# A change to a kernel

A Trainium2 kernel in Tile for eight cores. Each change is traced through the code before it is run; then its result is given, and at the end why.

## The inputs

From the reference program:

~~~python
D_MODEL = 1024
BATCH = 1
SEQ = 2048
DEPTH = 1
N_META = 16
D_MIX = D_MODEL
CONV_WIDTH = D_MIX // 4
HG_WIDTH = D_MIX // 2
HG_HEAD_DIM = 128
HG_HEADS = HG_WIDTH // HG_HEAD_DIM
POOL_WIDTH = D_MIX - CONV_WIDTH - HG_WIDTH
POOL_WINDOWS = (2, 4, 8, 16)
POOL_GROUPS = len(POOL_WINDOWS)
POOL_GROUP_DIM = POOL_WIDTH // POOL_GROUPS
SHORT_CONV_K = 3
FFN_CONV_K = 3
D_FF = 2816
CHUNK = 64
D_IN = 3 * CONV_WIDTH + 4 * HG_WIDTH + POOL_WIDTH
ALPHA = (2 * DEPTH) ** 0.25
BETA = (8 * DEPTH) ** -0.25
LN_EPS = 1e-5
RMS_EPS = 1e-6
F_FLOOR = 1e-30
SPLIT_SIZES = (CONV_WIDTH,) * 3 + (HG_WIDTH,) * 4 + (POOL_WIDTH,)
SPLIT_IDX = tuple(int(s) for s in np.cumsum(SPLIT_SIZES)[:-1])
kernel_name = "hymba_conv_hgrn2_pool_deepnorm"
_first_inputs = setup_float32
_narrow_inputs = setup_float32
~~~

The reference program's inputs, by name, type and shape, before any split over the cores:

~~~text
x: bfloat16 [1, 2048, 1024]
meta_tokens: bfloat16 [16, 1024]
hg_lower_bounds: bfloat16 [1, 512]
w_in: bfloat16 [1, 1024, 3072]
w_conv: bfloat16 [1, 256, 3]
w_pool: bfloat16 [1, 4, 64, 64]
pool_scale: bfloat16 [1, 256]
hg_norm_g: bfloat16 [1, 128]
w_o: bfloat16 [1, 1024, 1024]
ln1_g: bfloat16 [1, 1024]
ln1_b: bfloat16 [1, 1024]
w_up: bfloat16 [1, 1024, 5632]
w_ffn_conv: bfloat16 [1, 5632, 3]
b_ffn_conv: bfloat16 [1, 5632]
w_down: bfloat16 [1, 2816, 1024]
ln2_g: bfloat16 [1, 1024]
ln2_b: bfloat16 [1, 1024]
~~~

## The kernel

This version passes the check below. Parts that the changes do not touch are left out, as marked.

~~~python
import numpy as np
import ml_dtypes
import concourse.bass as bass
import concourse.tile as tile
from concourse import mybir
F32 = mybir.dt.float32
BF = mybir.dt.bfloat16
U8 = mybir.dt.uint8
ALU = mybir.AluOpType
ACTF = mybir.ActivationFunctionType
P = 128
HALO = 18
NT = 274
NY = 258
ALPHA = 2.0 ** 0.25
LN_EPS = 1e-5
RMS_EPS = 1e-6
F_FLOOR = 1e-30
WCOLS = 80
def input_shard_spec():
    return {}
def _core_table():
# ... lines 23 to 41 left out
    return t
def _masks():
    s = np.arange(P)[:, None]
    t = np.arange(P)[None, :]
    ms = [(s // 4 == t // 4) & (s <= t), (s // 16 == t // 16) & (s // 4 < t // 4), s // 16 < t // 16]
    m = np.stack(ms, 1).astype(np.uint8)
    return np.repeat(m[:, :, None, :], 4, axis=2)
def _consts():
    c = np.zeros((P, 4, P), np.float32)
    c[:, 0] = np.eye(P)
    c[:, 1] = 1.0
    c[:, 2] = np.eye(P) * ALPHA
    c[:, 3] = 1.0 / 1024
    return c.astype(ml_dtypes.bfloat16)
def _rev(ap):
    dims = [list(d) for d in ap.ap]
    st, n = dims[-1]
    dims[-1] = [-st, n]
    return bass.AP(tensor=ap.tensor, offset=ap.offset + st * (n - 1), ap=dims)
def kernel(tc, ins, outs):
    nc = tc.nc
    out = outs[0]
    PSUM = bass.MemoryType.PSUM
    with (
        nc.allow_low_precision("bf16 compute"),
        tc.tile_pool(name="cst", bufs=1) as cst,
        tc.tile_pool(name="big", bufs=1) as big,
        tc.tile_pool(name="work", bufs=2) as work,
        tc.tile_pool(name="psum", bufs=8, space=PSUM) as psum,
    ):
        def ps(name):
            return psum.tile([P, 512], F32, tag="ps", name=name)
# ... lines 74 to 77 left out
        OFF_B, OFF_C, OFF_D = 49152, 98304, 114688
        x2 = ins["x"][0]
        ct = cst.tile([P, WCOLS], F32, name="ct")
        cb16 = cst.tile([P, 4, P], BF, name="cb16")
        msk = cst.tile([P, 3, 512], U8, name="msk")
        xm = [big.tile([P, 1024], BF, offset=OFF_D + 2048 * i, name=f"xm{i}") for i in range(2)]
        xh = big.tile([HALO, 1024], BF, offset=OFF_D + 4096, name="xh")
        mh = big.tile([16, 1024], BF, offset=OFF_D + 6144, name="mh")
        w_in = ins["w_in"][0].rearrange("(k p) n -> p k n", p=P)
        cols = dict(f=(1280, 512), i=(1792, 512), q=(768, 512), g=(2304, 512),
                    p=(2816, 256), c=(0, 768))
        W = {}
        off = 0
        for nm, (c0, n) in cols.items():
            W[nm] = big.tile([P, 8, n], BF, offset=off, name=f"win_{nm}")
            off += 16 * n
        vecs = cst.tile([63, P], BF, name="vecs")
        fct = cst.tile([46, 384], BF, name="fct")
# ... lines 96 to 100 left out
        nc.sync.dma_start(ct[:], core_d[bass.ds(pid, 1)].rearrange("o p w -> p (o w)"))
        def load_w(nm, k0=0, k1=8):
            c0, n = cols[nm]
            nc.sync.dma_start(W[nm][:, k0:k1, :], w_in[:, k0:k1, c0:c0 + n])
# ... lines 105 to 115 left out
        nc.sync.dma_start(fct[44:46, :], ins["w_conv"][0].rearrange("(j p) t -> j (p t)", p=P))
        load_w("g")
        load_w("p")
        wpb = cst.tile([P, 2, P], BF, name="wpb")
        nc.gpsimd.memset(wpb[:], 0.0)
        ident = cb16[:, 0, :]
        ones = cb16[:, 1, :]
        aident = cb16[:, 2, :]
        mean = cb16[:, 3, :]
        dg = cst.tile([HALO, 36], BF, name="dg")
        nc.vector.tensor_copy(dg[:], ct[0:HALO, 32:68])
        hbig = cst.tile([P, 16], BF, name="hbig")
        nc.vector.tensor_scalar(hbig[:], ct[:, 0:16], -8192.0, 8192.0, ALU.mult, ALU.add)
        zero = cst.tile([P, 1], F32, name="zero")
        nc.vector.memset(zero[:], 0.0)
        epsr = cst.tile([P, 2], F32, name="epsr")
        nc.vector.memset(epsr[:, 0:1], RMS_EPS)
        nc.vector.memset(epsr[:, 1:2], LN_EPS)
        def region(start, end):
            at = [start]
            def alloc(name, shape, dtype):
                n = int(np.prod(shape[1:])) * mybir.dt.size(dtype)
                t = big.tile(shape, dtype, offset=at[0], name=name)
                at[0] += (n + 63) // 64 * 64
                assert at[0] <= end, (name, at[0] - end)
                return t
            return alloc
        dt = region(OFF_D + 8192, OFF_D + 61952)
        late = region(OFF_D, OFF_D + 8192)
        bt = region(OFF_B + 4 * 8192, OFF_C)
        NB = 288
        fg = bt("fg", [P, 4, NB], F32)
        R = bt("R", [P, 4, 272], F32)
# ... lines 149 to 151 left out
        KB = [[dt(f"K{i}", [P, 4, NB], BF) for i in range(4)]]
        KB.append([KB[0][3]] + [dt(f"K4_{i}", [P, 4, NB], BF) for i in range(1, 4)])
        K64 = dt("K64", [P, 4, NB], BF)
        KB.append([KB[1][3], KB[0][1], KB[0][2], K64])
        Q, Q4, Q16, Q64 = [dt(nm, [P, 4, NB], BF) for nm in ("Q", "Q4", "Q16", "Q64")]
# ... lines 157 to 161 left out
        D128 = dt("D128", [P, 4, 2], F32)
        itok = [dt(f"it{c}", [P if c < 2 else 32, 512], BF) for c in range(3)]
        kdT = [dt(f"kdT{c}", [P if c < 2 else 16, 4, P], BF) for c in range(3)]
        ssend = dt("ssend", [P, 520], BF)
        srecv = dt("srecv", [P, 8, 520], BF)
        CH = [(0, 128), (128, 128), (256, 32)]
# ... lines 168 to 177 left out
        def table_set(name, after):
            t = nc.scalar.preload_act_table_set(name)
            for a in after:
                tc.add_manual_dep(t.ins, a.ins.name, nosync, reason="table set follows the last user of the one before")
            return t
        def behind(inst, t):
            tc.add_manual_dep(inst.ins, t.ins.name, nosync, reason="uses the table set")
            return inst
        xT = cst.tile([P, 8, NT], BF, name="xT")
        for T in range(2):
            pt = psum.tile([P, 8, P], BF, tag="ps", name="pt")
            for k in range(8):
                nc.tensor.transpose(pt[:, k, :], xm[T][:, k * P:(k + 1) * P], ident)
            c0 = HALO + T * P
            nc.vector.tensor_copy(xT[:, 0:4, c0:c0 + P], pt[:, 0:4, :])
            nc.scalar.copy(xT[:, 4:8, c0:c0 + P], pt[:, 4:8, :])
# ... lines 194 to 199 left out
        A = [late("A0", [P, 4, NT], BF), late("A1", [P, 4, P + HALO], BF), late("A2", [32, 4, 32], BF)]
        for a in A:
            nc.gpsimd.memset(a[:], 0.0)
        def inproj(w, m):
            t = ps("pin")
            for k in range(8):
                nc.tensor.matmul(t[:, 0:NT], W[w][:, k, m * P:(m + 1) * P], xT[:, k, :], start=(k == 0), stop=(k == 7))
            return t
        K0 = KB[0][0]
        sigs = []
        tf = [ps(f"pf{h}") for h in range(4)]
        for k0 in (0, 4):
            for h in range(4):
# ... lines 213 to 224 left out
        t_silu = table_set("silu_and_others", sigs)
# ... lines 226 to 228 left out
        for c, (c0, n) in enumerate(CH):
# ... lines 230 to 234 left out
        for c in range(3):
            t = psum.tile([P, 4, P], BF, tag="ps", name="ptk")
# ... lines 237 to 246 left out
        with tc.collective(replica_groups=[list(range(8))], shared_outs=[srecv[:]], sems=1) as cc:
            (sem,) = cc.sems
            inc = cc.remote_dma_broadcast_einops(srecv[:], ssend[:], remote_sem=sem, repeat="R p f -> S p R f")
            cc.wait_inc(sem, inc, acquire=[srecv[:]])
            trig = cc.last_trigger
        def later(inst):
            tc.add_manual_dep(inst.ins, trig.ins.name, mybir.DependencyInfo(mybir.DependencyClass.Sync, mybir.DependencyReason.DATA), reason="weights queue behind the exchange")
        c0, n = cols["c"]
        later(nc.sync.dma_start(W["c"][:], w_in[:, :, c0:c0 + n]))
        for g in range(4):
            h = (g % 2) * 64
            later(nc.sync.dma_start(wpb[h:h + 64, g // 2, h:h + 64], ins["w_pool"][0, g]))
        wo = big.tile([P, 8, 1024], BF, offset=OFF_C, name="wo")
        later(nc.sync.dma_start(wo[:], ins["w_o"][0].rearrange("(k p) n -> p k n", p=P)))
        w_up = ins["w_up"][0].rearrange("(k p) (g n) -> p k g n", p=P, g=2)
        WU = {}
        def load_up(c, o):
            WU[c] = big.tile([P, 8, 2, 256], BF, offset=o, name=f"wup{c}")
            for g in range(2):
                later(nc.sync.dma_start(WU[c][:, :, g, :], w_up[:, :, g, 256 * c:256 * c + 256]))
        for c in range(4):
            load_up(c, OFF_B + 8192 * c)
        l2g = cst.tile([P, 1024], BF, name="l2g")
        l2b = cst.tile([P, 1024], BF, name="l2b")
# ... lines 271 to 282 left out
        def ksteps(lev, u, nblk, dec):
            for j in (1, 2, 3):
                s = KB[lev][j - 1]
                d = KB[lev][j]
                if u < 16:
                    sv = s[:].rearrange("p h (n b) -> p (h n) b", b=4 * u)
                    dv = d[:].rearrange("p h (n b) -> p (h n) b", b=4 * u)
                    D_ = dec[:, :, j:j + 1].to_broadcast([P, nblk, j * u])
                    nc.vector.tensor_mul(dv[:, :, 0:j * u], sv[:, :, 0:j * u], D_)
                    nc.scalar.copy(dv[:, :, j * u:j * u + u], KB[lev][0][:].rearrange("p h (n b) -> p (h n) b", b=4 * u)[:, :, j * u:j * u + u])
                else:
                    sv = s[:, :, 0:256].rearrange("p h (n b) -> p h n b", b=4 * u)
                    dv = d[:, :, 0:256].rearrange("p h (n b) -> p h n b", b=4 * u)
                    D_ = dec[:, :, :, j:j + 1].to_broadcast([P, 4, 4, j * u])
                    nc.vector.tensor_mul(dv[:, :, :, 0:j * u], sv[:, :, :, 0:j * u], D_)
                    nc.gpsimd.tensor_copy(dv[:, :, :, j * u:j * u + u], KB[lev][0][:, :, 0:256].rearrange("p h (n b) -> p h n b", b=4 * u)[:, :, :, j * u:j * u + u])
# ... lines 299 to 305 left out
        D16v = D16[:, :, 0:16].rearrange("p h (n b) -> p h n b", b=4)
# ... lines 307 to 310 left out
        D64v = D64[:].rearrange("p h (c two) -> p h c two", two=2)
        nc.vector.tensor_mul(D128[:].unsqueeze(3), D64v[:, :, :, 0:1], D64v[:, :, :, 1:2])
        def evac(lev, c, t, b, t0):
            n = CH[c][1]
            def v(x):
                x = x[:, :, 0:n]
                return x[:, :, t0:n] if b >= n else x.rearrange("p h (m b) -> p h m b", b=b)[:, :, :, t0:b]
            m = msk[0:n, lev, :].rearrange("p (h t) -> p h t", h=4)
            t = t[0:n, 0:4 * n].rearrange("p (h t) -> p h t", h=4)
            nc.vector.copy_predicated(v(A[c][:]), v(m), v(t))
        vt = cst.tile([P, 4, 64], F32, name="vt")
        for c, (c0, n) in enumerate(CH):
            t = ps("pA")
# ... lines 324 to 329 left out
        pv_ = psum.tile([P, 4, 64], BF, tag="ps", name="pv_")
# ... lines 331 to 335 left out
        fcb, l1g, l1b, psc, gno = vt[:, 0, 0:44], vt[:, 0, 44:52], vt[:, 0, 52:60], vt[:, 0, 60:62], vt[:, 0, 62:63]
        def fcw(jj, tp):
            return vt[:, 1 + tp, jj:jj + 1]
        def wcv(m, tp):
            return vt[:, 1 + tp, 44 + m:45 + m]
        Q4v = Q4[:].rearrange("p h (n b) -> p (h n) b", b=16)
        Q16v = Q16[:].rearrange("p h (n b) -> p (h n) b", b=16)
        nc.gpsimd.tensor_copy(Q16v[:, :, 0:4], Q4v[:, :, 0:4])
        nc.vector.tensor_mul(Q16v[:, :, 4:16].rearrange("p n (j b) -> p n j b", b=4), Q4v[:, :, 4:16].rearrange("p n (j b) -> p n j b", b=4),
                             E16[:].unsqueeze(3).to_broadcast([P, 72, 3, 4]))
        gs = late("gs", [P, 4, NY], BF)
        for c, (c0, n) in enumerate(CH):
            t = ps("pA")
            for h in range(4):
                for j in (1, 2, 3):
                    o_ = t[0:n, h * n:(h + 1) * n].rearrange("p (m b) -> p m b", b=16)[:, :, 4 * j:4 * j + 4]
                    r_ = Q4[:, h, c0:c0 + n].rearrange("p (m b) -> p m b", b=16)[:, :, 4 * j:4 * j + 4]
                    nc.tensor.matmul(o_, KB[1][j - 1][:, h, c0:c0 + n], r_, start=True, stop=True)
            evac(1, c, t, 16, 4)
        silus = []
        for h in range(4):
            t = inproj("g", h)
            silus.append(behind(nc.scalar.activation(gs[:, h, :], t[:, 16:NT], ACTF.Silu), t_silu))
        t_ln = table_set("natural_log_exp_and_others", silus)
        pd = []
        for m in range(2):
            t = inproj("p", m)
            v = work.tile([P, NT], F32, name="pv", tag="w", bufs=10)
            nc.scalar.copy(v[:], t[:, 0:NT])
            s = work.tile([P, NT], F32, name="pl_s", tag="w", bufs=10)
            s2 = work.tile([P, NT], F32, name="pl_s2", tag="w", bufs=10)
            nc.gpsimd.tensor_add(s[:, 1:NT], v[:, 1:NT], v[:, 0:NT - 1])
            if m == 0:
                nc.gpsimd.tensor_add(s2[64:128, 3:NT], s[64:128, 3:NT], s[64:128, 1:NT - 2])
                nc.gpsimd.tensor_copy(s2[0:64, 3:NT], s[0:64, 3:NT])
                fin = s2
            else:
                nc.gpsimd.tensor_add(s2[:, 3:NT], s[:, 3:NT], s[:, 1:NT - 2])
                s8 = work.tile([P, NT], F32, name="pl_s8", tag="w", bufs=10)
                nc.gpsimd.tensor_add(s8[:, 7:NT], s2[:, 7:NT], s2[:, 3:NT - 4])
                s16 = work.tile([P, NT], F32, name="pl_s16", tag="w", bufs=10)
                nc.gpsimd.tensor_add(s16[64:128, 16:NT], s8[64:128, 16:NT], s8[64:128, 8:NT - 8])
                nc.gpsimd.tensor_copy(s16[0:64, 16:NT], s8[0:64, 16:NT])
                fin = s16
            d = work.tile([P, NY], BF, name="pl_d", tag="wb", bufs=5)
            nc.vector.scalar_tensor_tensor(d[:], fin[:, 16:NT], ct[:, 70 + m:71 + m], v[:, 16:NT], ALU.mult, ALU.subtract)
            nc.vector.scalar_tensor_tensor(d[:, 0:1], fin[:, 16:17], ct[:, 68 + m:69 + m], v[:, 16:17], ALU.mult, ALU.subtract)
            pd.append(d)
        ksteps(2, 16, 16, D16v)
        nc.gpsimd.tensor_copy(Q64[:, :, 0:256].rearrange("p h (n b) -> p h n b", b=64)[:, :, :, 0:16],
                              Q16[:, :, 0:256].rearrange("p h (n b) -> p h n b", b=64)[:, :, :, 0:16])
        nc.gpsimd.tensor_copy(Q64[:, :, 256:272], Q16[:, :, 256:272])
        for j in (1, 2, 3):
            o_ = Q64[:, :, 0:256].rearrange("p h (n b) -> p h n b", b=64)[:, :, :, 16 * j:16 * j + 16]
            r_ = Q16[:, :, 0:256].rearrange("p h (n b) -> p h n b", b=64)[:, :, :, 16 * j:16 * j + 16]
            nc.vector.tensor_mul(o_, r_, E64[:, :, :, j - 1:j].to_broadcast([P, 4, 4, 16]))
        nc.vector.tensor_mul(Q64[:, :, 272:288], Q16[:, :, 272:288], D16[:, :, 16:17].to_broadcast([P, 4, 16]))
        t = ps("pAc")
        for h in range(4):
            nc.tensor.matmul(t[0:32, h * 32 + 16:h * 32 + 32], KB[2][0][:, h, 256:288], Q16[:, h, 272:288], start=True, stop=True)
        evac(2, 2, t, 128, 16)
        for c in range(2):
            c0 = 128 * c
            t = ps("pA")
            for h in range(4):
                for j in (1, 2, 3):
                    o_ = t[:, h * 128:(h + 1) * 128].rearrange("p (m b) -> p m b", b=64)[:, :, 16 * j:16 * j + 16]
                    r_ = Q16[:, h, c0:c0 + 128].rearrange("p (m b) -> p m b", b=64)[:, :, 16 * j:16 * j + 16]
                    nc.tensor.matmul(o_, KB[2][j - 1][:, h, c0:c0 + 128], r_, start=True, stop=True)
                nc.tensor.matmul(t[:, h * 128 + 64:h * 128 + 80], KB[2][0][:, h, c0:c0 + 128], Q16[:, h, c0 + 64:c0 + 80], start=True, stop=True)
            for h in range(4):
                nc.tensor.matmul(t[0:64, h * 128 + 64:h * 128 + 128], K64[:, h, c0:c0 + 64], Q64[:, h, c0 + 64:c0 + 128], start=True, stop=True, skip_group_check=True)
            evac(2, c, t, 128, 16)
        K64v = K64[:, :, 0:256].rearrange("p h (n b) -> p h n b", b=128)
        Q64v = Q64[:, :, 0:256].rearrange("p h (n b) -> p h n b", b=128)
        nc.vector.tensor_mul(K64v[:, :, :, 0:64], K64v[:, :, :, 0:64], D64v[:, :, :, 1:2].to_broadcast([P, 4, 2, 64]))
        nc.vector.tensor_mul(Q64v[:, :, :, 64:128], Q64v[:, :, :, 64:128], D64v[:, :, :, 0:1].to_broadcast([P, 4, 2, 64]))
        QC = dt("QC", [P, 4, HALO], BF)
        nc.vector.tensor_mul(QC[:], Q64[:, :, 256:NT], D128[:, :, 1:2].to_broadcast([P, 4, HALO]))
        t = ps("pAB")
        tv = t[:].rearrange("p (h t) -> p h t", h=4)
        for h in range(4):
            nc.tensor.matmul(tv[:, h, :], K64[:, h, 0:128], Q64[:, h, 128:256], start=True, stop=True)
        nc.scalar.copy(A[0][:, :, 128:256], tv)
        t = ps("pAC")
        tv = t[:, 0:8 * HALO].rearrange("p (c h t) -> p c h t", c=2, h=4)
        for h in range(4):
            nc.tensor.matmul(tv[:, 0, h, :], K64[:, h, 0:128], QC[:, h, :], start=True, stop=True)
            nc.tensor.matmul(tv[:, 1, h, :], K64[:, h, 128:256], Q64[:, h, 256:NT], start=True, stop=True)
        nc.scalar.copy(A[0][:, :, 256:NT], tv[:, 0])
        nc.scalar.copy(A[1][:, :, 128:146], tv[:, 1])
        nc.vector.tensor_mul(Q64[:, :, 128:256], Q64[:, :, 128:256], D128[:, :, 0:1].to_broadcast([P, 4, 128]))
        nc.vector.tensor_mul(QC[:], QC[:], D128[:, :, 0:1].to_broadcast([P, 4, HALO]))
        wgt = late("wgt", [P, 4, 8], F32)
        dall = late("dall", [P, 4, 8], F32)
        rd = srecv[:, :, 512:520].bitcast(F32).rearrange("p r h -> p h r")
        mk = ct[:, 16:24].unsqueeze(1).to_broadcast([P, 4, 8])
        imk = ct[:, 24:32].unsqueeze(1).to_broadcast([P, 4, 8])
        nc.vector.tensor_mul(dall[:], rd, mk)
        nc.vector.tensor_add(dall[:], dall[:], imk)
        nc.vector.memset(wgt[:, :, 7:8], 1.0)
        for j in range(6, -1, -1):
            nc.vector.tensor_mul(wgt[:, :, j:j + 1], wgt[:, :, j + 1:j + 2], dall[:, :, j + 1:j + 2])
        nc.vector.tensor_mul(wgt[:], wgt[:], mk)
        Sin = late("Sin", [P, 512], BF)
        dgm = dt("dgm", [P, 4, 7, P], BF)
        for h in range(4):
            for j in range(7):
                w_ = wgt[:, h, j:j + 1]
                if h < 2:
                    nc.vector.tensor_scalar(dgm[:, h, j, :], ident, w_, None, ALU.mult)
                elif h == 2:
                    nc.scalar.mul(dgm[:, h, j, :], ident, w_)
                else:
                    nc.gpsimd.tensor_scalar(dgm[:, h, j, :], ident, w_, None, ALU.mult)
        to = [ps(f"po{h}") for h in range(4)]
        for h in range(4):
            t = to[h]
            hs = slice(128 * h, 128 * h + 128)
            nc.tensor.matmul(t[:, 0:NT], itok[0][:, hs], A[0][:, h, :], start=True, stop=False, skip_group_check=True)
            nc.tensor.matmul(t[:, 128:NT], itok[1][:, hs], A[1][:, h, :], start=False, stop=False, skip_group_check=True)
            nc.tensor.matmul(t[:, 256:NT], itok[2][:, hs], A[2][:, h, 0:HALO], start=False, stop=False, skip_group_check=True)
        t = ps("pSin")
        for h in range(4):
            for j in range(7):
                nc.tensor.matmul(t[:, 128 * h:128 * h + 128], dgm[:, h, j, :], srecv[:, j, 128 * h:128 * h + 128], start=(j == 0), stop=(j == 6))
            nc.scalar.copy(Sin[:, 128 * h:128 * h + 128], t[:, 128 * h:128 * h + 128])
        yT = big.tile([P, 8, NY], BF, offset=0, name="yT")
        for h in range(4):
            t = to[h]
            hs = slice(128 * h, 128 * h + 128)
            nc.tensor.matmul(t[:, 0:256], Sin[:, hs], Q64[:, h, 0:256], start=False, stop=False, skip_group_check=True)
            nc.tensor.matmul(t[:, 256:NT], Sin[:, hs], QC[:, h, :], start=False, stop=True, skip_group_check=True)
            sq = work.tile([P, NY], BF, name="sq", tag="wb", bufs=5)
            nc.scalar.activation(sq[:], t[:, 16:NT], ACTF.Square)
            og = work.tile([P, NY], F32, name="og", tag="w", bufs=10)
            nc.vector.tensor_mul(og[:], t[:, 16:NT], gs[:, h, :])
            t2 = ps("pss")
            nc.tensor.matmul(t2[:, 0:NY], ones, sq[:], start=True, stop=True)
            rl = work.tile([P, NY], F32, name="rl", tag="w", bufs=10)
            behind(nc.scalar.activation(rl[:], t2[:, 0:NY], ACTF.Ln, bias=epsr[:, 0:1], scale=1.0 / 128), t_ln)
            behind(nc.scalar.activation(rl[:], rl[:], ACTF.Exp, scale=-0.5), t_ln)
            nc.vector.scalar_tensor_tensor(yT[:, 2 + h, :], og[:], gno, rl[:], ALU.mult, ALU.mult)
        for m in range(2):
            t2 = ps("ppool")
            nc.tensor.matmul(t2[:, 0:NY], wpb[:, m, :], pd[m][:], start=True, stop=True)
            nc.scalar.mul(yT[:, 6 + m, :], t2[:, 0:NY], psc[:, m:m + 1])
        def conv(m):
            tcc = inproj("c", 2 + m)
            cc_s = work.tile([P, NT], F32, name="cc_s", tag="w", bufs=10)
            nc.scalar.copy(cc_s[:], tcc[:, 0:NT])
            tcv = inproj("c", 4 + m)
            pr = work.tile([P, NT], F32, name="pr", tag="w", bufs=10)
            nc.vector.tensor_mul(pr[:], cc_s[:], tcv[:, 0:NT])
            cv = work.tile([P, NY], F32, name="cv", tag="w", bufs=10)
            nc.scalar.mul(cv[:], pr[:, 16:NT], wcv(m, 2))
            nc.vector.scalar_tensor_tensor(cv[:], pr[:, 15:NT - 1], wcv(m, 1), cv[:], ALU.mult, ALU.add)
            nc.vector.scalar_tensor_tensor(cv[:], pr[:, 14:NT - 2], wcv(m, 0), cv[:], ALU.mult, ALU.add)
            tcb = inproj("c", m)
            nc.vector.tensor_mul(yT[:, m, :], cv[:], tcb[:, 16:NT])
        conv(0)
        conv(1)
        for c in (4, 5):
            load_up(c, OFF_B + 8192 * c)
        for c in range(6, 11):
            load_up(c, 8192 * (c - 5))
        HW = NY // 2
        ln = region(OFF_D + 8192, OFF_D + 45056)
        z = ln("z", [P, 8, NY], BF)
        zsq = ln("zsq", [P, 8, NY], BF)
        x1 = big.tile([P, 8, NY], BF, offset=OFF_D + 56320, name="x1")
        KO = (0, 1, 6, 7, 2, 3, 4, 5)
        GRP = ((0, 1, 2), (3, 4, 5), (6, 7))
        tmq = [None, None]
        def mix(H, g):
            cs = slice(H * HW, H * HW + HW)
            fs = GRP[g]
            t = ps("pmix")
            for i_, f in enumerate(fs):
                for n_, k in enumerate(KO):
                    nc.tensor.matmul(t[:, i_ * HW:i_ * HW + HW], wo[:, k, f * P:(f + 1) * P], yT[:, k, cs], start=(n_ == 0), stop=(n_ == 7))
            f0, f1 = fs[0], fs[-1] + 1
            nc.vector.scalar_tensor_tensor(z[:, f0:f1, cs], xT[:, f0:f1, 16 + H * HW:16 + H * HW + HW], ALPHA,
                                           t[:, 0:HW * len(fs)].rearrange("p (f t) -> p f t", t=HW), ALU.mult, ALU.add)
            nc.scalar.activation(zsq[:, f0:f1, cs], z[:, f0:f1, cs], ACTF.Square)
        def stats(H, g):
            cs = slice(H * HW, H * HW + HW)
            if g == 0:
                tmq[H] = (ps("pmu"), ps("psq"))
            tm, tq = tmq[H]
            for f in GRP[g]:
                nc.tensor.matmul(tm[:, 0:HW], mean, z[:, f, cs], start=(f == 0), stop=(f == 7))
                nc.tensor.matmul(tq[:, 0:HW], mean, zsq[:, f, cs], start=(f == 0), stop=(f == 7))
        ND = [[ln(f"zn{H}{g}", [P, 2, HW], F32) for g in range(4)] for H in range(2)]
        lnx = []
        def norm1(H):
            cs = slice(H * HW, H * HW + HW)
            tm, tq = tmq[H]
# ... lines 534 to 542 left out
            return rs
        def apply1(H, rs):
            cs = slice(H * HW, H * HW + HW)
            for g in range(4):
                zn = ND[H][g]
                nc.vector.tensor_mul(zn[:], zn[:], rs[:].unsqueeze(1).to_broadcast([P, 2, HW]))
                for f in (2 * g, 2 * g + 1):
                    if f in (3, 5, 7):
                        nc.gpsimd.tensor_scalar(x1[:, f, cs], zn[:, f - 2 * g, :], l1g[:, f:f + 1], l1b[:, f:f + 1], ALU.mult, ALU.add)
                    else:
                        nc.scalar.activation(x1[:, f, cs], zn[:, f - 2 * g, :], ACTF.Identity, bias=l1b[:, f:f + 1], scale=l1g[:, f:f + 1])
# ... lines 554 to 570 left out
        WD = [big.tile([P, 11, 1024], BF, offset=OFF_D + 22528 * i, name=f"wdn{i}") for i in range(2)]
# ... lines 572 to 574 left out
        act = big.tile([P, 22, 256], BF, offset=OFF_D + 45056, name="act")
        def up_mm(t, j, g, c0, n):
            wt = WU[j // 2]
            o = (j % 2) * P
            for k in range(8):
                nc.tensor.matmul(t[:, c0:c0 + n], wt[:, k, g, o:o + P], x1[:, k, c0:c0 + n], start=(k == 0), stop=(k == 7))
        pre = {}
        silus2 = []
        NPRE = 4
        for H in range(2):
# ... lines 585 to 589 left out
        for j in range(22):
            u = []
            for g in range(2):
# ... lines 593 to 598 left out
                a = work.tile([P, 256], F32, name=f"u{g}", tag="w", bufs=10)
# ... lines 600 to 603 left out
            sl = work.tile([P, 256], F32, name="sl", tag="w", bufs=10)
# ... lines 605 to 607 left out
        for T in range(2):
# ... lines 609 to 615 left out
            st = work.tile([P, 2, 6], F32, name="st")
            for n_ in range(2):
                nc.vector.bn_stats(st[:, n_, :], tt[n_][:])
            mv = work.tile([P, 2], F32, name="mv")
            nc.vector.bn_aggr(mv[:], st[:].rearrange("p a b -> p (a b)"))
            r2 = work.tile([P, 2], F32, name="r2")
# ... lines 622 to 624 left out
            ob = work.tile([P, 1024], BF, name="ob")
# ... lines 626 to 630 left out
            gat = big.tile([P, 8, 1024], BF, offset=OFF_B + 16384 * T, name=f"gat{T}")
# ... lines 632 to 637 left out
~~~

## The check

Each version is built for the chip and then run in the instruction-level simulator with its race detector on. The run must end, and the outputs must be finite and agree with the reference within bounds. A version can fail by a data race, a semaphore race, a deadlock, NaN or inf, wrong values, a read of memory that it has not written, or a refusal by the build. The simulator fills memory that was never written with NaN and refuses most reads of bytes that still belong to an earlier tile. Tile gives a tile its slot at its first write; tiles of one tag take their slots in the order in which the code first writes them, while other ready work may be reordered; a deadlock over slots is found when the kernel is built.

## Change 1, to the kernel above

~~~diff
--- before.py
+++ after.py
@@ -118,6 +118,10 @@
         load_w("p")
         wpb = cst.tile([P, 2, P], BF, name="wpb")
         nc.gpsimd.memset(wpb[:], 0.0)
+        for g in range(4):
+            h = (g % 2) * 64
+            nc.sync.dma_start(wpb[h:h + 64, g // 2, h:h + 64], ins["w_pool"][0, g])
+        load_w("c")
         ident = cb16[:, 0, :]
         ones = cb16[:, 1, :]
         aident = cb16[:, 2, :]
@@ -183,7 +187,14 @@
         def behind(inst, t):
             tc.add_manual_dep(inst.ins, t.ins.name, nosync, reason="uses the table set")
             return inst
+        warm = cst.tile([P, 512], BF, name="warm")
+        nc.vector.memset(warm[:], 1.0)
+        tw = ps("warm")
+        def warmup(n):
+            for _ in range(n):
+                nc.tensor.matmul(tw[:], warm[:, 0:128], warm[:], start=True, stop=True)
         xT = cst.tile([P, 8, NT], BF, name="xT")
+        warmup(8)
         for T in range(2):
             pt = psum.tile([P, 8, P], BF, tag="ps", name="pt")
             for k in range(8):
@@ -205,6 +216,7 @@
             for k in range(8):
                 nc.tensor.matmul(t[:, 0:NT], W[w][:, k, m * P:(m + 1) * P], xT[:, k, :], start=(k == 0), stop=(k == 7))
             return t
+        warmup(3)
         K0 = KB[0][0]
         sigs = []
         tf = [ps(f"pf{h}") for h in range(4)]
@@ -251,11 +263,6 @@
             trig = cc.last_trigger
         def later(inst):
             tc.add_manual_dep(inst.ins, trig.ins.name, mybir.DependencyInfo(mybir.DependencyClass.Sync, mybir.DependencyReason.DATA), reason="weights queue behind the exchange")
-        c0, n = cols["c"]
-        later(nc.sync.dma_start(W["c"][:], w_in[:, :, c0:c0 + n]))
-        for g in range(4):
-            h = (g % 2) * 64
-            later(nc.sync.dma_start(wpb[h:h + 64, g // 2, h:h + 64], ins["w_pool"][0, g]))
         wo = big.tile([P, 8, 1024], BF, offset=OFF_C, name="wo")
         later(nc.sync.dma_start(wo[:], ins["w_o"][0].rearrange("(k p) n -> p k n", p=P)))
         w_up = ins["w_up"][0].rearrange("(k p) (g n) -> p k g n", p=P, g=2)
@@ -343,45 +350,6 @@
         nc.gpsimd.tensor_copy(Q16v[:, :, 0:4], Q4v[:, :, 0:4])
         nc.vector.tensor_mul(Q16v[:, :, 4:16].rearrange("p n (j b) -> p n j b", b=4), Q4v[:, :, 4:16].rearrange("p n (j b) -> p n j b", b=4),
                              E16[:].unsqueeze(3).to_broadcast([P, 72, 3, 4]))
-        gs = late("gs", [P, 4, NY], BF)
-        for c, (c0, n) in enumerate(CH):
-            t = ps("pA")
-            for h in range(4):
-                for j in (1, 2, 3):
-                    o_ = t[0:n, h * n:(h + 1) * n].rearrange("p (m b) -> p m b", b=16)[:, :, 4 * j:4 * j + 4]
-                    r_ = Q4[:, h, c0:c0 + n].rearrange("p (m b) -> p m b", b=16)[:, :, 4 * j:4 * j + 4]
-                    nc.tensor.matmul(o_, KB[1][j - 1][:, h, c0:c0 + n], r_, start=True, stop=True)
-            evac(1, c, t, 16, 4)
-        silus = []
-        for h in range(4):
-            t = inproj("g", h)
-            silus.append(behind(nc.scalar.activation(gs[:, h, :], t[:, 16:NT], ACTF.Silu), t_silu))
-        t_ln = table_set("natural_log_exp_and_others", silus)
-        pd = []
-        for m in range(2):
-            t = inproj("p", m)
-            v = work.tile([P, NT], F32, name="pv", tag="w", bufs=10)
-            nc.scalar.copy(v[:], t[:, 0:NT])
-            s = work.tile([P, NT], F32, name="pl_s", tag="w", bufs=10)
-            s2 = work.tile([P, NT], F32, name="pl_s2", tag="w", bufs=10)
-            nc.gpsimd.tensor_add(s[:, 1:NT], v[:, 1:NT], v[:, 0:NT - 1])
-            if m == 0:
-                nc.gpsimd.tensor_add(s2[64:128, 3:NT], s[64:128, 3:NT], s[64:128, 1:NT - 2])
-                nc.gpsimd.tensor_copy(s2[0:64, 3:NT], s[0:64, 3:NT])
-                fin = s2
-            else:
-                nc.gpsimd.tensor_add(s2[:, 3:NT], s[:, 3:NT], s[:, 1:NT - 2])
-                s8 = work.tile([P, NT], F32, name="pl_s8", tag="w", bufs=10)
-                nc.gpsimd.tensor_add(s8[:, 7:NT], s2[:, 7:NT], s2[:, 3:NT - 4])
-                s16 = work.tile([P, NT], F32, name="pl_s16", tag="w", bufs=10)
-                nc.gpsimd.tensor_add(s16[64:128, 16:NT], s8[64:128, 16:NT], s8[64:128, 8:NT - 8])
-                nc.gpsimd.tensor_copy(s16[0:64, 16:NT], s8[0:64, 16:NT])
-                fin = s16
-            d = work.tile([P, NY], BF, name="pl_d", tag="wb", bufs=5)
-            nc.vector.scalar_tensor_tensor(d[:], fin[:, 16:NT], ct[:, 70 + m:71 + m], v[:, 16:NT], ALU.mult, ALU.subtract)
-            nc.vector.scalar_tensor_tensor(d[:, 0:1], fin[:, 16:17], ct[:, 68 + m:69 + m], v[:, 16:17], ALU.mult, ALU.subtract)
-            pd.append(d)
-        ksteps(2, 16, 16, D16v)
         nc.gpsimd.tensor_copy(Q64[:, :, 0:256].rearrange("p h (n b) -> p h n b", b=64)[:, :, :, 0:16],
                               Q16[:, :, 0:256].rearrange("p h (n b) -> p h n b", b=64)[:, :, :, 0:16])
         nc.gpsimd.tensor_copy(Q64[:, :, 256:272], Q16[:, :, 256:272])
@@ -390,111 +358,199 @@
             r_ = Q16[:, :, 0:256].rearrange("p h (n b) -> p h n b", b=64)[:, :, :, 16 * j:16 * j + 16]
             nc.vector.tensor_mul(o_, r_, E64[:, :, :, j - 1:j].to_broadcast([P, 4, 4, 16]))
         nc.vector.tensor_mul(Q64[:, :, 272:288], Q16[:, :, 272:288], D16[:, :, 16:17].to_broadcast([P, 4, 16]))
-        t = ps("pAc")
-        for h in range(4):
-            nc.tensor.matmul(t[0:32, h * 32 + 16:h * 32 + 32], KB[2][0][:, h, 256:288], Q16[:, h, 272:288], start=True, stop=True)
-        evac(2, 2, t, 128, 16)
-        for c in range(2):
-            c0 = 128 * c
-            t = ps("pA")
-            for h in range(4):
-                for j in (1, 2, 3):
-                    o_ = t[:, h * 128:(h + 1) * 128].rearrange("p (m b) -> p m b", b=64)[:, :, 16 * j:16 * j + 16]
-                    r_ = Q16[:, h, c0:c0 + 128].rearrange("p (m b) -> p m b", b=64)[:, :, 16 * j:16 * j + 16]
-                    nc.tensor.matmul(o_, KB[2][j - 1][:, h, c0:c0 + 128], r_, start=True, stop=True)
-                nc.tensor.matmul(t[:, h * 128 + 64:h * 128 + 80], KB[2][0][:, h, c0:c0 + 128], Q16[:, h, c0 + 64:c0 + 80], start=True, stop=True)
-            for h in range(4):
-                nc.tensor.matmul(t[0:64, h * 128 + 64:h * 128 + 128], K64[:, h, c0:c0 + 64], Q64[:, h, c0 + 64:c0 + 128], start=True, stop=True, skip_group_check=True)
-            evac(2, c, t, 128, 16)
-        K64v = K64[:, :, 0:256].rearrange("p h (n b) -> p h n b", b=128)
-        Q64v = Q64[:, :, 0:256].rearrange("p h (n b) -> p h n b", b=128)
-        nc.vector.tensor_mul(K64v[:, :, :, 0:64], K64v[:, :, :, 0:64], D64v[:, :, :, 1:2].to_broadcast([P, 4, 2, 64]))
-        nc.vector.tensor_mul(Q64v[:, :, :, 64:128], Q64v[:, :, :, 64:128], D64v[:, :, :, 0:1].to_broadcast([P, 4, 2, 64]))
+        yT = big.tile([P, 8, NY], BF, offset=0, name="yT")
+        gs = late("gs", [P, 4, NY], BF)
         QC = dt("QC", [P, 4, HALO], BF)
-        nc.vector.tensor_mul(QC[:], Q64[:, :, 256:NT], D128[:, :, 1:2].to_broadcast([P, 4, HALO]))
-        t = ps("pAB")
-        tv = t[:].rearrange("p (h t) -> p h t", h=4)
-        for h in range(4):
-            nc.tensor.matmul(tv[:, h, :], K64[:, h, 0:128], Q64[:, h, 128:256], start=True, stop=True)
-        nc.scalar.copy(A[0][:, :, 128:256], tv)
-        t = ps("pAC")
-        tv = t[:, 0:8 * HALO].rearrange("p (c h t) -> p c h t", c=2, h=4)
-        for h in range(4):
-            nc.tensor.matmul(tv[:, 0, h, :], K64[:, h, 0:128], QC[:, h, :], start=True, stop=True)
-            nc.tensor.matmul(tv[:, 1, h, :], K64[:, h, 128:256], Q64[:, h, 256:NT], start=True, stop=True)
-        nc.scalar.copy(A[0][:, :, 256:NT], tv[:, 0])
-        nc.scalar.copy(A[1][:, :, 128:146], tv[:, 1])
-        nc.vector.tensor_mul(Q64[:, :, 128:256], Q64[:, :, 128:256], D128[:, :, 0:1].to_broadcast([P, 4, 128]))
-        nc.vector.tensor_mul(QC[:], QC[:], D128[:, :, 0:1].to_broadcast([P, 4, HALO]))
-        wgt = late("wgt", [P, 4, 8], F32)
-        dall = late("dall", [P, 4, 8], F32)
-        rd = srecv[:, :, 512:520].bitcast(F32).rearrange("p r h -> p h r")
-        mk = ct[:, 16:24].unsqueeze(1).to_broadcast([P, 4, 8])
-        imk = ct[:, 24:32].unsqueeze(1).to_broadcast([P, 4, 8])
-        nc.vector.tensor_mul(dall[:], rd, mk)
-        nc.vector.tensor_add(dall[:], dall[:], imk)
-        nc.vector.memset(wgt[:, :, 7:8], 1.0)
-        for j in range(6, -1, -1):
-            nc.vector.tensor_mul(wgt[:, :, j:j + 1], wgt[:, :, j + 1:j + 2], dall[:, :, j + 1:j + 2])
-        nc.vector.tensor_mul(wgt[:], wgt[:], mk)
-        Sin = late("Sin", [P, 512], BF)
-        dgm = dt("dgm", [P, 4, 7, P], BF)
-        for h in range(4):
-            for j in range(7):
-                w_ = wgt[:, h, j:j + 1]
-                if h < 2:
-                    nc.vector.tensor_scalar(dgm[:, h, j, :], ident, w_, None, ALU.mult)
-                elif h == 2:
-                    nc.scalar.mul(dgm[:, h, j, :], ident, w_)
+        QF = dt("QF", [P, 4, 256], BF)
+        QCF = dt("QCF", [P, 4, HALO], BF)
+        K128, Q128 = KB[0][0], Q
+        E = mybir.EngineType
+        with tc.manual_schedule(engines={E.PE, E.DVE, E.Pool}):
+            for c, (c0, n) in enumerate(CH):
+                t = ps("pA")
+                for h in range(4):
+                    for j in (1, 2, 3):
+                        o_ = t[0:n, h * n:(h + 1) * n].rearrange("p (m b) -> p m b", b=16)[:, :, 4 * j:4 * j + 4]
+                        r_ = Q4[:, h, c0:c0 + n].rearrange("p (m b) -> p m b", b=16)[:, :, 4 * j:4 * j + 4]
+                        nc.tensor.matmul(o_, KB[1][j - 1][:, h, c0:c0 + n], r_, start=True, stop=True)
+                evac(1, c, t, 16, 4)
+            ksteps(2, 16, 16, D16v)
+            K64v = K64[:, :, 0:256].rearrange("p h (n b) -> p h n b", b=128)
+            Q64v = Q64[:, :, 0:256].rearrange("p h (n b) -> p h n b", b=128)
+            K128v = K128[:, :, 0:256].rearrange("p h (n b) -> p h n b", b=128)
+            Q128v = Q128[:, :, 0:256].rearrange("p h (n b) -> p h n b", b=128)
+            nc.vector.tensor_mul(K128v[:, :, :, 0:64], K64v[:, :, :, 0:64], D64v[:, :, :, 1:2].to_broadcast([P, 4, 2, 64]))
+            nc.gpsimd.tensor_copy(K128v[:, :, :, 64:128], K64v[:, :, :, 64:128])
+            nc.vector.tensor_mul(Q128v[:, :, :, 64:128], Q64v[:, :, :, 64:128], D64v[:, :, :, 0:1].to_broadcast([P, 4, 2, 64]))
+            nc.gpsimd.tensor_copy(Q128v[:, :, :, 0:64], Q64v[:, :, :, 0:64])
+            nc.vector.tensor_mul(QC[:], Q64[:, :, 256:NT], D128[:, :, 1:2].to_broadcast([P, 4, HALO]))
+            silus = []
+            for h in range(4):
+                t = inproj("g", h)
+                silus.append(behind(nc.scalar.activation(gs[:, h, :], t[:, 16:NT], ACTF.Silu), t_silu))
+            t_ln = table_set("natural_log_exp_and_others", silus)
+            t = ps("pAc")
+            for h in range(4):
+                nc.tensor.matmul(t[0:32, h * 32 + 16:h * 32 + 32], KB[2][0][:, h, 256:288], Q16[:, h, 272:288], start=True, stop=True)
+            evac(2, 2, t, 128, 16)
+            for c in range(2):
+                c0 = 128 * c
+                t = ps("pA")
+                for h in range(4):
+                    for j in (1, 2, 3):
+                        o_ = t[:, h * 128:(h + 1) * 128].rearrange("p (m b) -> p m b", b=64)[:, :, 16 * j:16 * j + 16]
+                        r_ = Q16[:, h, c0:c0 + 128].rearrange("p (m b) -> p m b", b=64)[:, :, 16 * j:16 * j + 16]
+                        nc.tensor.matmul(o_, KB[2][j - 1][:, h, c0:c0 + 128], r_, start=True, stop=True)
+                    nc.tensor.matmul(t[:, h * 128 + 64:h * 128 + 80], KB[2][0][:, h, c0:c0 + 128], Q16[:, h, c0 + 64:c0 + 80], start=True, stop=True)
+                for h in range(4):
+                    nc.tensor.matmul(t[0:64, h * 128 + 64:h * 128 + 128], K64[:, h, c0:c0 + 64], Q64[:, h, c0 + 64:c0 + 128], start=True, stop=True, skip_group_check=True)
+                evac(2, c, t, 128, 16)
+            t = ps("pAB")
+            tv = t[:].rearrange("p (h t) -> p h t", h=4)
+            for h in range(4):
+                nc.tensor.matmul(tv[:, h, :], K128[:, h, 0:128], Q128[:, h, 128:256], start=True, stop=True)
+            nc.scalar.copy(A[0][:, :, 128:256], tv)
+            t = ps("pAC")
+            tv = t[:, 0:8 * HALO].rearrange("p (c h t) -> p c h t", c=2, h=4)
+            for h in range(4):
+                nc.tensor.matmul(tv[:, 0, h, :], K128[:, h, 0:128], QC[:, h, :], start=True, stop=True)
+                nc.tensor.matmul(tv[:, 1, h, :], K128[:, h, 128:256], Q64[:, h, 256:NT], start=True, stop=True)
+            nc.scalar.copy(A[0][:, :, 256:NT], tv[:, 0])
+            nc.scalar.copy(A[1][:, :, 128:146], tv[:, 1])
+            nc.gpsimd.tensor_copy(QF[:, :, 0:128], Q128[:, :, 0:128])
+            nc.vector.tensor_mul(QF[:, :, 128:256], Q128[:, :, 128:256], D128[:, :, 0:1].to_broadcast([P, 4, 128]))
+            nc.vector.tensor_mul(QCF[:], QC[:], D128[:, :, 0:1].to_broadcast([P, 4, HALO]))
+            wgt = late("wgt", [P, 4, 8], F32)
+            dall = late("dall", [P, 4, 8], F32)
+            rd = srecv[:, :, 512:520].bitcast(F32).rearrange("p r h -> p h r")
+            mk = ct[:, 16:24].unsqueeze(1).to_broadcast([P, 4, 8])
+            imk = ct[:, 24:32].unsqueeze(1).to_broadcast([P, 4, 8])
+            nc.vector.memset(wgt[:, :, 7:8], 1.0)
+            nc.vector.tensor_mul(dall[:], rd, mk)
+            nc.vector.tensor_add(dall[:], dall[:], imk)
+            for j in range(6, -1, -1):
+                nc.vector.tensor_mul(wgt[:, :, j:j + 1], wgt[:, :, j + 1:j + 2], dall[:, :, j + 1:j + 2])
+            nc.vector.tensor_mul(wgt[:], wgt[:], mk)
+            Sin = late("Sin", [P, 512], BF)
+            bt2 = region(OFF_B + 4 * 8192, OFF_C)
+            dgm = bt2("dgm", [P, 4, 7, P], BF)
+            for h in (0, 2, 3, 1):
+                for j in range(7):
+                    w_ = wgt[:, h, j:j + 1]
+                    if h < 2:
+                        nc.vector.tensor_scalar(dgm[:, h, j, :], ident, w_, None, ALU.mult)
+                    elif h == 2:
+                        nc.scalar.mul(dgm[:, h, j, :], ident, w_)
+                    else:
+                        nc.gpsimd.tensor_scalar(dgm[:, h, j, :], ident, w_, None, ALU.mult)
+            pvs = []
+            for m in range(2):
+                t = inproj("p", m)
+                v = bt2(f"pv{m}", [P, NT], F32)
+                nc.scalar.copy(v[:], t[:, 0:NT])
+                pvs.append(v)
+            fins = []
+            for m in range(2):
+                v = pvs[m]
+                s = work.tile([P, NT], F32, name="pl_s", tag="w", bufs=10)
+                s2 = bt2("pl_s2", [P, NT], F32) if m == 0 else work.tile([P, NT], F32, name="pl_s2", tag="w", bufs=10)
+                nc.gpsimd.tensor_add(s[:, 1:NT], v[:, 1:NT], v[:, 0:NT - 1])
+                if m == 0:
+                    nc.gpsimd.tensor_add(s2[64:128, 3:NT], s[64:128, 3:NT], s[64:128, 1:NT - 2])
+                    nc.gpsimd.tensor_copy(s2[0:64, 3:NT], s[0:64, 3:NT])
+                    fins.append(s2)
                 else:
-                    nc.gpsimd.tensor_scalar(dgm[:, h, j, :], ident, w_, None, ALU.mult)
-        to = [ps(f"po{h}") for h in range(4)]
-        for h in range(4):
-            t = to[h]
-            hs = slice(128 * h, 128 * h + 128)
-            nc.tensor.matmul(t[:, 0:NT], itok[0][:, hs], A[0][:, h, :], start=True, stop=False, skip_group_check=True)
-            nc.tensor.matmul(t[:, 128:NT], itok[1][:, hs], A[1][:, h, :], start=False, stop=False, skip_group_check=True)
-            nc.tensor.matmul(t[:, 256:NT], itok[2][:, hs], A[2][:, h, 0:HALO], start=False, stop=False, skip_group_check=True)
-        t = ps("pSin")
-        for h in range(4):
-            for j in range(7):
-                nc.tensor.matmul(t[:, 128 * h:128 * h + 128], dgm[:, h, j, :], srecv[:, j, 128 * h:128 * h + 128], start=(j == 0), stop=(j == 6))
-            nc.scalar.copy(Sin[:, 128 * h:128 * h + 128], t[:, 128 * h:128 * h + 128])
-        yT = big.tile([P, 8, NY], BF, offset=0, name="yT")
-        for h in range(4):
-            t = to[h]
-            hs = slice(128 * h, 128 * h + 128)
-            nc.tensor.matmul(t[:, 0:256], Sin[:, hs], Q64[:, h, 0:256], start=False, stop=False, skip_group_check=True)
-            nc.tensor.matmul(t[:, 256:NT], Sin[:, hs], QC[:, h, :], start=False, stop=True, skip_group_check=True)
-            sq = work.tile([P, NY], BF, name="sq", tag="wb", bufs=5)
-            nc.scalar.activation(sq[:], t[:, 16:NT], ACTF.Square)
-            og = work.tile([P, NY], F32, name="og", tag="w", bufs=10)
-            nc.vector.tensor_mul(og[:], t[:, 16:NT], gs[:, h, :])
-            t2 = ps("pss")
-            nc.tensor.matmul(t2[:, 0:NY], ones, sq[:], start=True, stop=True)
-            rl = work.tile([P, NY], F32, name="rl", tag="w", bufs=10)
-            behind(nc.scalar.activation(rl[:], t2[:, 0:NY], ACTF.Ln, bias=epsr[:, 0:1], scale=1.0 / 128), t_ln)
-            behind(nc.scalar.activation(rl[:], rl[:], ACTF.Exp, scale=-0.5), t_ln)
-            nc.vector.scalar_tensor_tensor(yT[:, 2 + h, :], og[:], gno, rl[:], ALU.mult, ALU.mult)
-        for m in range(2):
-            t2 = ps("ppool")
-            nc.tensor.matmul(t2[:, 0:NY], wpb[:, m, :], pd[m][:], start=True, stop=True)
-            nc.scalar.mul(yT[:, 6 + m, :], t2[:, 0:NY], psc[:, m:m + 1])
-        def conv(m):
-            tcc = inproj("c", 2 + m)
-            cc_s = work.tile([P, NT], F32, name="cc_s", tag="w", bufs=10)
-            nc.scalar.copy(cc_s[:], tcc[:, 0:NT])
-            tcv = inproj("c", 4 + m)
-            pr = work.tile([P, NT], F32, name="pr", tag="w", bufs=10)
-            nc.vector.tensor_mul(pr[:], cc_s[:], tcv[:, 0:NT])
-            cv = work.tile([P, NY], F32, name="cv", tag="w", bufs=10)
-            nc.scalar.mul(cv[:], pr[:, 16:NT], wcv(m, 2))
-            nc.vector.scalar_tensor_tensor(cv[:], pr[:, 15:NT - 1], wcv(m, 1), cv[:], ALU.mult, ALU.add)
-            nc.vector.scalar_tensor_tensor(cv[:], pr[:, 14:NT - 2], wcv(m, 0), cv[:], ALU.mult, ALU.add)
-            tcb = inproj("c", m)
-            nc.vector.tensor_mul(yT[:, m, :], cv[:], tcb[:, 16:NT])
-        conv(0)
-        conv(1)
+                    nc.gpsimd.tensor_add(s2[:, 3:NT], s[:, 3:NT], s[:, 1:NT - 2])
+                    s8 = work.tile([P, NT], F32, name="pl_s8", tag="w", bufs=10)
+                    nc.gpsimd.tensor_add(s8[:, 7:NT], s2[:, 7:NT], s2[:, 3:NT - 4])
+                    s16 = bt2("pl_s16", [P, NT], F32)
+                    nc.gpsimd.tensor_add(s16[64:128, 16:NT], s8[64:128, 16:NT], s8[64:128, 8:NT - 8])
+                    nc.gpsimd.tensor_copy(s16[0:64, 16:NT], s8[0:64, 16:NT])
+                    fins.append(s16)
+            t = ps("pSin")
+            for h in (0, 2, 3, 1):
+                for j in range(7):
+                    nc.tensor.matmul(t[:, 128 * h:128 * h + 128], dgm[:, h, j, :], srecv[:, j, 128 * h:128 * h + 128], start=(j == 0), stop=(j == 6))
+                nc.scalar.copy(Sin[:, 128 * h:128 * h + 128], t[:, 128 * h:128 * h + 128])
+            to = [ps(f"po{h}") for h in range(4)]
+            for h in range(4):
+                t = to[h]
+                hs = slice(128 * h, 128 * h + 128)
+                nc.tensor.matmul(t[:, 0:NT], itok[0][:, hs], A[0][:, h, :], start=True, stop=False, skip_group_check=True)
+                nc.tensor.matmul(t[:, 128:NT], itok[1][:, hs], A[1][:, h, :], start=False, stop=False, skip_group_check=True)
+                nc.tensor.matmul(t[:, 256:NT], itok[2][:, hs], A[2][:, h, 0:HALO], start=False, stop=False, skip_group_check=True)
+            for h in range(4):
+                t = to[h]
+                hs = slice(128 * h, 128 * h + 128)
+                nc.tensor.matmul(t[:, 0:256], Sin[:, hs], QF[:, h, :], start=False, stop=False, skip_group_check=True)
+                nc.tensor.matmul(t[:, 256:NT], Sin[:, hs], QCF[:, h, :], start=False, stop=True, skip_group_check=True)
+            og = [bt2(f"og{h}", [P, NY], F32) for h in range(4)]
+            def rms_a(h):
+                t = to[h]
+                sq = work.tile([P, NY], BF, name="sq", tag="wb", bufs=5)
+                nc.scalar.activation(sq[:], t[:, 16:NT], ACTF.Square)
+                nc.vector.tensor_mul(og[h][:], t[:, 16:NT], gs[:, h, :])
+                return sq
+            def rms_b(h, sq):
+                t2 = ps("pss")
+                nc.tensor.matmul(t2[:, 0:NY], ones, sq[:], start=True, stop=True)
+                rl = work.tile([P, NY], F32, name="rl", tag="w", bufs=10)
+                behind(nc.scalar.activation(rl[:], t2[:, 0:NY], ACTF.Ln, bias=epsr[:, 0:1], scale=1.0 / 128), t_ln)
+                behind(nc.scalar.activation(rl[:], rl[:], ACTF.Exp, scale=-0.5), t_ln)
+                return rl
+            def rms_c(h, rl):
+                nc.vector.scalar_tensor_tensor(yT[:, 2 + h, :], og[h][:], gno, rl[:], ALU.mult, ALU.mult)
+            def conv_a(m):
+                tcc = inproj("c", 2 + m)
+                cc_s = work.tile([P, NT], F32, name="cc_s", tag="w", bufs=10)
+                nc.scalar.copy(cc_s[:], tcc[:, 0:NT])
+                return cc_s
+            def conv_b(m, cc_s):
+                tcv = inproj("c", 4 + m)
+                pr = work.tile([P, NT], F32, name="pr", tag="w", bufs=10)
+                nc.vector.tensor_mul(pr[:], cc_s[:], tcv[:, 0:NT])
+                cv = work.tile([P, NY], F32, name="cv", tag="w", bufs=10)
+                nc.scalar.mul(cv[:], pr[:, 16:NT], wcv(m, 2))
+                return pr, cv
+            def conv_c(m, pr, cv):
+                nc.vector.scalar_tensor_tensor(cv[:], pr[:, 15:NT - 1], wcv(m, 1), cv[:], ALU.mult, ALU.add)
+                nc.vector.scalar_tensor_tensor(cv[:], pr[:, 14:NT - 2], wcv(m, 0), cv[:], ALU.mult, ALU.add)
+            def conv_d(m, cv):
+                tcb = inproj("c", m)
+                nc.vector.tensor_mul(yT[:, m, :], cv[:], tcb[:, 16:NT])
+            pd = [work.tile([P, NY], BF, name="pl_d", tag="wb", bufs=5) for m in range(2)]
+            def pool_d(m):
+                fin, v, d = fins[m], pvs[m], pd[m]
+                nc.vector.scalar_tensor_tensor(d[:], fin[:, 16:NT], ct[:, 70 + m:71 + m], v[:, 16:NT], ALU.mult, ALU.subtract)
+                nc.vector.scalar_tensor_tensor(d[:, 0:1], fin[:, 16:17], ct[:, 68 + m:69 + m], v[:, 16:17], ALU.mult, ALU.subtract)
+            def pool_m(m):
+                t2 = ps("ppool")
+                nc.tensor.matmul(t2[:, 0:NY], wpb[:, m, :], pd[m][:], start=True, stop=True)
+                nc.scalar.mul(yT[:, 6 + m, :], t2[:, 0:NY], psc[:, m:m + 1])
+            sq0 = rms_a(0)
+            sq1 = rms_a(1)
+            cc0 = conv_a(0)
+            rl0 = rms_b(0, sq0)
+            rl1 = rms_b(1, sq1)
+            sq2 = rms_a(2)
+            sq3 = rms_a(3)
+            rms_c(0, rl0)
+            x0 = conv_b(0, cc0)
+            rl2 = rms_b(2, sq2)
+            rl3 = rms_b(3, sq3)
+            rms_c(1, rl1)
+            conv_c(0, *x0)
+            cc1 = conv_a(1)
+            rms_c(2, rl2)
+            rms_c(3, rl3)
+            x1_ = conv_b(1, cc1)
+            pool_d(0)
+            pool_d(1)
+            conv_d(0, x0[1])
+            conv_c(1, *x1_)
+            pool_m(0)
+            pool_m(1)
+            conv_d(1, x1_[1])
         for c in (4, 5):
             load_up(c, OFF_B + 8192 * c)
         for c in range(6, 11):
@@ -504,12 +560,22 @@
         z = ln("z", [P, 8, NY], BF)
         zsq = ln("zsq", [P, 8, NY], BF)
         x1 = big.tile([P, 8, NY], BF, offset=OFF_D + 56320, name="x1")
-        KO = (0, 1, 6, 7, 2, 3, 4, 5)
+        KO = (2, 3, 4, 5, 6, 7, 0, 1)
         GRP = ((0, 1, 2), (3, 4, 5), (6, 7))
         tmq = [None, None]
         def mix(H, g):
             cs = slice(H * HW, H * HW + HW)
             fs = GRP[g]
+            if (H, g) == (0, 0):
+                tg = [ps("pmix") for f in fs]
+                for ks in (KO[0:6], KO[6:8]):
+                    for i_, f in enumerate(fs):
+                        for k in ks:
+                            nc.tensor.matmul(tg[i_][:, 0:HW], wo[:, k, f * P:(f + 1) * P], yT[:, k, cs], start=(k == KO[0]), stop=(k == KO[7]))
+                for i_, f in enumerate(fs):
+                    nc.vector.scalar_tensor_tensor(z[:, f, cs], xT[:, f, 16:16 + HW], ALPHA, tg[i_][:, 0:HW], ALU.mult, ALU.add)
+                    nc.scalar.activation(zsq[:, f, cs], z[:, f, cs], ACTF.Square)
+                return
             t = ps("pmix")
             for i_, f in enumerate(fs):
                 for n_, k in enumerate(KO):
~~~

### Trace

1. The hunks, in order.
 - wpb and W["c"] DMAs move ahead of the exchange.
 - A `warm` tile (1024 B per partition) and PSUM tile `tw` (tag "ps") are added, with 8 and then 3 matmuls.
 - The `later` loads of W["c"] and wpb go.
 - The level 1 matmuls, silus, pool branch and `ksteps(2, ...)` move; the Q64 build now precedes them.
 - The main block is rewritten under `tc.manual_schedule(engines={E.PE, E.DVE, E.Pool})`. It adds QF and QCF, K128 = `KB[0][0]`, Q128 = `Q`, and region `bt2` over the bytes of `bt`.
 - `KO` is reordered, and `mix(0,0)` uses three PSUM tiles.

2. Early loads. W["c"] starts after f, i, q and g (8192 each) and p (4096): 36864, and ends at 36864 + 16·768 = 49152 = OFF_B. `load_up` 6 to 10 covers 8192 to 49152 and is written after the last `inproj("c", m)`, so tracked accesses order it. The wpb memset on Pool comes before the four DMAs in code, a tracked write after write. `wpb` is first read in `pool_m`. Nothing else shares these bytes.

3. Warmup. `nc.vector.memset(warm[:], 1.0)` writes all 512 columns before the first matmul. The output `tw[:]` is 512 fp32, exactly one bank, each matmul with start and stop. `tw` is never read, and its last access is `warmup(3)`. Live "ps" tiles are then tw, the transposes, and later four `tf`. tw can be released before tf needs its slots, since its last write comes first in code. No slot cycle appears.

4. Does K128 destroy something still needed? `KB[1][0]` is `KB[0][3]`, and `KB[2]` is `[KB[1][3], KB[0][1], KB[0][2], K64]`. Neither later level contains `KB[0][0]`. Level 0 readers are earlier in code (partly left out), so the overwrite is a tracked write after read. Q is likewise used only before `Q16`; printed later lines read Q4, Q16 and Q64. Coverage of K128 0:256: with b=128 and n=2, the DVE writes 0:64 and 128:192, the Pool 64:128 and 192:256. Q128 is covered the same way with the halves swapped. All bytes that the matmuls read are written.

5. Is the arithmetic the same? Before, K64's first halves were multiplied by `D64v[..., 1:2]` in place after the level 2 matmuls. Now the product goes to K128 and K64 keeps its plain values for `K64[:, h, c0:c0 + 64]`. So moving it ahead of those matmuls is harmless. QC is Q64[256:NT] times D128[1] in both. For pAC, `Q64[:, h, 256:NT]` was never scaled before either. QF holds Q128 0:128 and Q128 128:256 times D128[0]; the old Q64 held the same at that point. QCF is QC times D128[0], now a separate tile, so pAC reads plain QC. The values agree.

6. Level 2 inputs. `ksteps(2, 16, 16, D16v)` takes the `else` branch: j=1 writes `KB[0][1]`, j=2 `KB[0][2]`, j=3 `K64`, columns 0:256. The matmuls for c=0,1 read only up to 256, and pAc reads `KB[2][0]` 256:288, which ksteps does not write. Q64 is complete before: 16-column blocks by copy, j=1..3 by DVE, 256:272 by Pool, 272:288 by DVE. K64 is written before `K128v` reads it.

7. `bt2` space: dgm 4·7·128·2 = 7168; pv0, pv1, pl_s2, pl_s16 at 1152 each = 4608; four og at 1088 = 4352. The sum is 16128 against 16384. The older owners are fg, R and tiles in left-out lines. The printed D16v and D64v uses precede dgm in code, whichever region holds them. `load_up` 4 and 5 over the same bytes come after every bt2 reader in code. `late`: 2240 + 1216 + 256 + 2112 + 128 + 128 + 1024 = 7104, under 8192. `dt` loses dgm and gains 2240, so it shrinks.

8. Total SBUF. x1 ends at 114688 + 60448 = 175136, and dt can reach 176640 at most. Named cst tiles with warm come to about 15136; work is w 11200, wb 2720, ob 4096 and small tiles 256, so 18272. The sum with the x1 end is 208544, and with the dt limit 210048. The Trainium skill's SBUF page gives about 208 KiB usable, leaving about 4,300 or 2,800. Tiles in left-out lines (norm1's rs among them) could narrow this; growth here is at most 1024, partly offset if dt was the top. The risk stays open but small.

9. Slots of "w" under a fixed order. First writes are pl_s, pl_s, pl_s2, pl_s8, cc0, rl0, rl1, pr0, cv0, rl2, then rl3 as the eleventh. rl3 needs the first pl_s, whose readers are a Pool add and a Pool copy, both on earlier lines. cc1, pr1 and cv1 take the next three, also Pool tiles. DVE order is og0 to og3, `rms_c(0, rl0)`, pr0, `rms_c(1, rl1)`, and each wait points to an earlier line. "wb": sq0 to sq3, pd0, then pd1 as sixth, which needs sq0; `rms_b(0, sq0)` read it earlier. The early `work.tile` calls for pd take no slot until `pool_d`.

10. Slots of "ps". pSin is drained by four Sin copies. Then po0 to po3 hold four of eight, followed by pin, pss0, pss1, pin. Each is drained by ACT or DVE lines written before its reuse, and rms_a frees the po tiles. Executed in code order, no point needs more than eight, so engines in that same order cannot form a cycle. DVE stops at `dall` for the exchange, but ssend is produced before the collective, so no core's send waits on this block.

11. Accumulation. In pSin, groups for h = 0, 2, 3, 1 each close at j=6 before the next start, on separate columns. The skill's PSUM page says first_mm clears bits of the bank, not data, so finished columns survive. In po, only the first matmul starts, over 0:NT; the Sin products add. In `mix(0,0)` three groups are open together, but in three tiles and hence three banks; start falls on k=2 and stop on k=1, and `KO` holds all eight k. For other mixes the index n_ still marks first and last.

12. Activation tables and the pool. `t_ln` waits on the four silus and Ln/Exp are behind it. s2 reads s from column 1, s8 from 3, s16 from 8; fins are read from 16, all written. pd columns 0:NY are written before pool_m.

13. Weighing. The riskiest new access is the overwrite of `KB[0][0]` and `Q` as K128 and Q128; it is closed by the `KB` lists, which keep `KB[0][0]` out of levels 1 and 2, and for `Q` by the later lines, which read Q4, Q16 and Q64. What remains is the left-out space and the builder's handling of the fixed order. The forecast is that the version passes.

Verdict before the run: it passes the check (chance of passing: 83 in 100).

### Result

The version passed the check.

## Why change 1 passed

A near version deadlocked:

~~~text
concourse.bass_interp.DeadlockException: Deadlock detected!
Tile gat0_2022 (needed by I-2023, InstRemoteDMABroadcastHostgenTriggerAnt from kernel.py::697) is waiting for a slot of tag 'offset=49152 bytes=16384 bufs=1 align_bytes=32' of pool 'big' (bufs=1); live tiles on the bytes of that tag's free slots: wup0_431, wup1_434.
Tile og_855 (needed by I-890, InstTensorTensor from kernel.py::491) is waiting for a slot of tag 'w' of pool 'work' (bufs=10); all of that tag's slots are held by cc_s_873, og_852, og_853, og_854, pl_s16_792, pl_s2_782, pv_768, pv_779, rl_877, rl_882.
[cut]
~~~

From that version to this one:

~~~diff
--- before.py
+++ after.py
@@ -433,5 +433,6 @@
             nc.vector.tensor_mul(wgt[:], wgt[:], mk)
             Sin = late("Sin", [P, 512], BF)
-            dgm = big.tile([P, 4, 7, P], BF, offset=OFF_B + 4 * 8192, name="dgm")
+            bt2 = region(OFF_B + 4 * 8192, OFF_C)
+            dgm = bt2("dgm", [P, 4, 7, P], BF)
             for h in (0, 2, 3, 1):
                 for j in range(7):
@@ -446,5 +447,5 @@
             for m in range(2):
                 t = inproj("p", m)
-                v = work.tile([P, NT], F32, name="pv", tag="w", bufs=10)
+                v = bt2(f"pv{m}", [P, NT], F32)
                 nc.scalar.copy(v[:], t[:, 0:NT])
                 pvs.append(v)
@@ -453,5 +454,5 @@
                 v = pvs[m]
                 s = work.tile([P, NT], F32, name="pl_s", tag="w", bufs=10)
-                s2 = work.tile([P, NT], F32, name="pl_s2", tag="w", bufs=10)
+                s2 = bt2("pl_s2", [P, NT], F32) if m == 0 else work.tile([P, NT], F32, name="pl_s2", tag="w", bufs=10)
                 nc.gpsimd.tensor_add(s[:, 1:NT], v[:, 1:NT], v[:, 0:NT - 1])
                 if m == 0:
@@ -463,5 +464,5 @@
                     s8 = work.tile([P, NT], F32, name="pl_s8", tag="w", bufs=10)
                     nc.gpsimd.tensor_add(s8[:, 7:NT], s2[:, 7:NT], s2[:, 3:NT - 4])
-                    s16 = work.tile([P, NT], F32, name="pl_s16", tag="w", bufs=10)
+                    s16 = bt2("pl_s16", [P, NT], F32)
                     nc.gpsimd.tensor_add(s16[64:128, 16:NT], s8[64:128, 16:NT], s8[64:128, 8:NT - 8])
                     nc.gpsimd.tensor_copy(s16[0:64, 16:NT], s8[0:64, 16:NT])
@@ -484,5 +485,5 @@
                 nc.tensor.matmul(t[:, 0:256], Sin[:, hs], QF[:, h, :], start=False, stop=False, skip_group_check=True)
                 nc.tensor.matmul(t[:, 256:NT], Sin[:, hs], QCF[:, h, :], start=False, stop=True, skip_group_check=True)
-            og = [work.tile([P, NY], F32, name="og", tag="w", bufs=10) for h in range(4)]
+            og = [bt2(f"og{h}", [P, NY], F32) for h in range(4)]
             def rms_a(h):
                 t = to[h]
~~~

The place that could most easily have broken is the supply of tag "w" slots in the block under `tc.manual_schedule(engines={E.PE, E.DVE, E.Pool})`. DVE runs there in code order: the four `og` multiplies in `rms_a` come before `pool_d(0)` and `pool_d(1)`.

In the near version both pv tiles, pl_s2 of m=0, pl_s16 and the four og tiles were "w" tiles. The message lists the ten holders: two pv, one pl_s2, pl_s16, three og, cc_s and two rl. The waiting `og_855` is the fourth og.

The pv, pl_s2 and pl_s16 tiles are freed only by `pool_d`, which DVE reaches after the fourth og. The earlier og tiles are freed by `rms_c`, also later on DVE, and each rl by the same `rms_c`. cc_s is freed by the `pr` multiply in `conv_b`, later on DVE too. So DVE waits for slots that only its own later instructions free. The gat0 wait on wup0 and wup1 is likely downstream.

This version gives those eight tiles fixed bytes: `bt2(f"pv{m}", ...)`, `bt2("pl_s2", ...)`, `bt2("pl_s16", ...)`, `bt2(f"og{h}", ...)`. Of the tiles left in "w", no first write waits for a slot that a later line frees. The rule, a slot is free only after its tile's last access, fits the message: each of the ten holders still has a later access in the code.

On a chip. No chip run of this version is shown, and a pass in the simulator leaves that open.

The trace in hindsight. The forecast was right. Step 9 decided it: its order of first writes, ending "rl3 as the eleventh", has no pv or og, and each reuse waits on an earlier line. Step 7 adds up the new `bt2` bytes to 16128 of 16384, which recounts.

Step 8's "the dt limit 210048" is 176640 + 15136 + 18272, an upper bound, as its "at most" says. Step 6 is wrong where it gives "columns 0:256" for all three j: with u = 16, j=1 and j=2 write only the first 32 and 48 of every 64 columns. The matmuls read the other columns too, but `evac(2, ...)` masks those products or the K64 matmul overwrites them, as before the change, so the verdict does not move.

Step 4 (level 0 readers), step 7 (other owners of the region) and step 8 (unseen tiles) lean on left-out lines. The pass settles the space doubt and the builder's handling of the fixed order for this build.

To carry over. When a change fixes engine order with `tc.manual_schedule`, list for each tag the tiles still live at every first write, and check that none waits for a slot which only a later instruction of the same engine frees.
